# A change to a kernel

A Trainium2 kernel in Tile for eight cores. Each change is traced through the code before it is run; then its result is given, and at the end why.

## The inputs

From the reference program:

~~~python
D_MODEL = 1024
BATCH = 1
SEQ = 1024
DEPTH = 2
GRID_W = 64
CTX_LEN = 256
HEAD_DIM = 64
N_Q_HEADS = 8
N_KV_HEADS = 2
Q_PER_KV = N_Q_HEADS // N_KV_HEADS
ATTN_WIDTH = N_Q_HEADS * HEAD_DIM
KV_WIDTH = N_KV_HEADS * HEAD_DIM
N_FOURIER_GROUPS = 8
FOURIER_GROUP_DIM = 64
FOURIER_WIDTH = N_FOURIER_GROUPS * FOURIER_GROUP_DIM
MIX_WIDTH = ATTN_WIDTH + FOURIER_WIDTH
IN_WIDTH = ATTN_WIDTH + 2 * KV_WIDTH + FOURIER_WIDTH
WINDOW = 128
BLOCK = 128
FFN_HIDDEN = -(-8 * D_MODEL // (3 * 256)) * 256
ROPE_THETA = 10000.0
ROPE_PAIRS_PER_AXIS = HEAD_DIM // 4
RMS_EPS = 1e-6
N_MOD = 6
NEG_INF = -1e30
kernel_name = 'hybrid_fourier_windowed_gqa_dit_block'
_drawn_inputs = setup_float32
def setup_float32(seed: int = 0) -> dict:
    key = jax.random.key(0)
    ks = jax.random.split(key, 17)
    f32 = jnp.float32
    D = D_MODEL
    def nrm(k, shape, s):
        return jax.random.normal(k, shape, f32) * s
    return {
        'x': nrm(ks[0], (BATCH, SEQ, D), 1.0),
        'c': nrm(ks[1], (BATCH, D), 1.0),
        'ctx': nrm(ks[2], (BATCH, CTX_LEN, D), 1.0),
        'c_ctx': nrm(ks[3], (D,), 1.0),
        'w_ada': nrm(ks[4], (DEPTH, D, N_MOD * D), 0.5 * D ** -0.5),
        'b_ada': nrm(ks[5], (DEPTH, N_MOD * D), 0.02),
        'norm_pre_mix': 1.0 + nrm(ks[6], (DEPTH, D), 0.05),
        'norm_post_mix': 1.0 + nrm(ks[7], (DEPTH, D), 0.05),
        'norm_pre_ffn': 1.0 + nrm(ks[8], (DEPTH, D), 0.05),
        'norm_post_ffn': 1.0 + nrm(ks[9], (DEPTH, D), 0.05),
        'w_in': nrm(ks[10], (DEPTH, D, IN_WIDTH), D ** -0.5),
        'w_out': nrm(ks[11], (DEPTH, MIX_WIDTH, D), MIX_WIDTH ** -0.5),
        'w_fourier': nrm(ks[12], (DEPTH, N_FOURIER_GROUPS, FOURIER_GROUP_DIM, FOURIER_GROUP_DIM), FOURIER_GROUP_DIM ** -0.5),
        'sink': nrm(ks[13], (DEPTH, N_Q_HEADS), 0.5),
        'w_gate': nrm(ks[14], (DEPTH, D, FFN_HIDDEN), D ** -0.5),
        'w_up': nrm(ks[15], (DEPTH, D, FFN_HIDDEN), D ** -0.5),
        'w_down': nrm(ks[16], (DEPTH, FFN_HIDDEN, D), FFN_HIDDEN ** -0.5),
    }
def setup_float32(seed=0):
    import zlib
    import numpy as np
    out = dict(_drawn_inputs(seed))
    spreads = {}
    factors = {'norm_pre_mix': 2.73, 'norm_post_mix': 2.752, 'norm_post_ffn': 2.807, 'sink': 64.0}
    for name, (base, spread) in spreads.items():
        noise = np.random.default_rng([zlib.crc32(name.encode()), seed]).standard_normal(out[name].shape)
        drawn = base * np.exp(spread * noise) if base else spread * noise
        out[name] = __import__('jax').numpy.asarray(drawn.astype(out[name].dtype))
    for name, factor in factors.items():
        out[name] = (out[name] * factor).astype(out[name].dtype)
    return out
def setup_inputs():
    return {k: jnp.asarray(v).astype(jnp.bfloat16) for k, v in setup_float32(0).items()}
~~~

## The kernel

This version passes the check below.

~~~python
import numpy as np
import ml_dtypes
import concourse.bass as bass
from concourse import mybir
from concourse.libnrt import PhysicalAddress, get_dma_mask_from_physical
from concourse.replica_groups import logical_to_physical_core_id
BF = mybir.dt.bfloat16
F32 = mybir.dt.float32
I32 = mybir.dt.int32
AF = mybir.ActivationFunctionType
OP = mybir.AluOpType
AX = mybir.AxisListType
G8 = [list(range(8))]
D, S, C = 1024, 1024, 256
NX, NC = 128, 32
T0 = NX + NC
HID = 2816
NH = HID // 128
EPS = 1e-6
MS = {mybir.EngineType.PE, mybir.EngineType.Activation, mybir.EngineType.DVE}
CT = slice(NX - NC, NX)
ALL = ("core_a", "core_b", "hbm")
O_COS, O_SIN, O_MASK, O_ID, O_SW, O_C64, O_CSC, O_CS = 0, 128, 256, 512, 640, 768, 1024, 1152
NCONST = O_CS + 2048
def input_shard_spec():
    return {
        "x": (None, ALL, None),
        "ctx": (None, ALL, None),
        "w_ada": (None, ALL, None),
        "c": (None, ALL),
        "c_ctx": (ALL,),
    }
def build_consts():
    bf = ml_dtypes.bfloat16
    out = np.zeros((8, 128, NCONST), np.float64)
    p = np.arange(128)
    d = p % 64
    pair = d // 2
    freqs = 10000.0 ** (-np.arange(16, dtype=np.float64) / 16)
    sw = np.zeros((128, 128))
    for i in range(64):
        sw[2 * i + 1, 2 * i] = -1.0
        sw[2 * i, 2 * i + 1] = 1.0
    e = np.arange(64)
    ang64 = 2 * np.pi * ((e[:, None] * e[None, :]) % 64) / 64
    c64 = np.zeros((128, 2, 128))
    for g in range(2):
        sl = slice(64 * g, 64 * g + 64)
        c64[sl, 0, sl] = np.cos(ang64) / 8
        c64[sl, 1, sl] = -np.sin(ang64) / 8
    for r in range(8):
        t = r * 128 + np.arange(128)
        row, col = t // 64, t % 64
        pos = np.where((pair < 16)[:, None], row[None, :], col[None, :])
        ang = pos * freqs[pair % 16][:, None]
        out[r, :, O_COS:O_COS + 128] = np.cos(ang)
        out[r, :, O_SIN:O_SIN + 128] = np.sin(ang)
        q = np.arange(128)
        mp = np.where(q[None, :] >= q[:, None], 0.0, -1e30)
        mn = np.where(q[None, :] <= q[:, None], 0.0, -1e30)
        if r == 0:
            mp[:] = -1e30
        if r == 7:
            mn[:] = -1e30
        out[r, :, O_MASK:O_MASK + 128] = mp
        out[r, :, O_MASK + 128:O_MASK + 256] = mn
        out[r, :, O_ID:O_ID + 128] = np.eye(128)
        out[r, :, O_SW:O_SW + 128] = sw
        out[r, :, O_C64:O_C64 + 256] = c64.reshape(128, 256)
        for a in range(2):
            n = a * 128 + p
            k = r * 32 + np.arange(32)
            ang = 2 * np.pi * ((n[:, None] * k[None, :]) % 256) / 256
            out[r, :, O_CSC + a * 64:O_CSC + a * 64 + 32] = np.cos(ang) / 16
            out[r, :, O_CSC + a * 64 + 32:O_CSC + a * 64 + 64] = np.sin(ang) / 16
        for b in range(8):
            n = b * 128 + p
            ang = 2 * np.pi * ((n[:, None] * t[None, :]) % 1024) / 1024
            o = O_CS + b * 256
            out[r, :, o:o + 128] = np.cos(ang) / 32
            out[r, :, o + 128:o + 256] = np.sin(ang) / 32
    return out.astype(bf)
def kernel(tc, ins, outs):
    nc = tc.nc
    out = outs[0]
    V, A, P, PE, SP = nc.vector, nc.scalar, nc.gpsimd, nc.tensor, nc.sync
    cd = nc.inline_tensor(build_consts(), name="core_consts")
    with (
        tc.sbuf_pool(name="cst", bufs=1) as cst,
        tc.sbuf_pool(name="wts", bufs=1) as wts,
        tc.sbuf_pool(name="chk", bufs=18) as chk,
        tc.sbuf_pool(name="act", bufs=1) as act,
        tc.sbuf_pool(name="tmp", bufs=3) as tmp,
        tc.sbuf_pool(name="two", bufs=2) as two,
        tc.sbuf_pool(name="ring", bufs=4) as ring,
        tc.psum_pool(name="pm", bufs=4) as pm,
        tc.psum_pool(name="pb", bufs=2) as pb,
    ):
        pid_s = SP.partition_id()
        pid_v = V.partition_id()
        pid_o = nc.partition_id()
        start = tc.manual_schedule(engines=MS)
        start.__enter__()
        cc_ = act.tile([128, 2], BF, name="cc")
        A.dma_start(out=cc_[:, 0:1], in_=ins["c"].rearrange("o p -> p o"))
        A.dma_start(out=cc_[:, 1:2], in_=ins["c_ctx"].rearrange("(p o) -> p o", o=1))
        xr = act.tile([128, 1024], BF, name="xr")
        cr = act.tile([128, 1024], BF, name="cr")[CT]
        rows = act.tile([64, 128], BF, name="rows")
        browsx = act.tile([96, 128], BF, name="brows")
        def load_norm(i, nm):
            A.dma_start(out=rows[16 * i:16 * i + 16, :], in_=ins[nm].rearrange("l (k p) -> (l k) p", p=128))
        one = cst.tile([1, 1], F32, name="one")
        P.memset(one[:], 1.0)
        def act_table(func, after):
            junk = tmp.tile([1, 1], F32, name="junk")
            A.activation(junk[:], after, func, scale=0.0, bias=one[:])
        act_table(AF.Silu, one[:])
        A.dma_start(out=browsx[:], in_=ins["b_ada"].rearrange("l (k p) -> (l k) p", p=128))
        load_norm(0, "norm_pre_mix")
        sink = act.tile([128, 16], BF, name="sink")
        P.memset(sink[:], 0.0)
        K = cst.tile([128, O_CS], BF, name="K")
        CS = cst.tile([128, 8, 256], BF, name="CS")
        wf = [cst.tile([128, 4, 128], BF, name=f"wf{l}") for l in range(2)]
        ident = K[:, O_ID:O_ID + 128]
        wdma, hold = [], []
        def wload(eng, o, i):
            ins_ = eng.dma_start(out=o, in_=i)
            wdma.append(ins_)
            if hold:
                tc.add_manual_dep(
                    ins_.ins, hold[-1].ins.name,
                    mybir.DependencyInfo(mybir.DependencyClass.Sync, mybir.DependencyReason.DATA),
                    reason="the exchange goes first")
            if len(wdma) > 3:
                tc.add_manual_dep(
                    ins_.ins, wdma[-4].ins.name,
                    mybir.DependencyInfo(mybir.DependencyClass.Sync, mybir.DependencyReason.DATA),
                    reason="bound the weight loads in flight")
            return ins_
        def load_ada(l, j):
            t = chk.tile([128, 2048], BF, name="chunk")
            wload(SP, t[:], ins["w_ada"][l, :, 2048 * j:2048 * j + 2048])
            return t
        def load_win(l):
            t = wts.tile([128, 8, 1280], BF, name="win")
            for c0, c1, n in ((512, 768, 1), (0, 512, 2), (768, 1280, 2)):
                kn = 8 // n
                for h in range(n):
                    wload(SP, t[:, kn * h:kn * h + kn, c0:c1],
                          ins["w_in"][l, h * kn * 128:(h + 1) * kn * 128, c0:c1].rearrange("(k p) n -> p k n", p=128))
            return t
        def load_wout(l):
            t = wts.tile([128, 8, 1024], BF, name="wout")
            w = ins["w_out"][l]
            for g in range(2):
                wload(SP, t[64 * g:64 * g + 64, 0:4, :],
                      w[256 * g:256 * g + 256, :].rearrange("(j p) n -> p j n", p=64))
            for h in range(2):
                wload(SP, t[:, 4 + 2 * h:6 + 2 * h, :],
                      w[512 + 256 * h:768 + 256 * h, :].rearrange("(k p) n -> p k n", p=128))
            return t
        def load_gu(l, js):
            gu = []
            for j in js:
                pair = []
                for nm in ("w_gate", "w_up"):
                    t = chk.tile([128, 2048], BF, name="chunk")
                    tv = t[:].rearrange("p (k n) -> p k n", k=8)
                    wload(SP, tv, ins[nm][l, :, j * 256:(j + 1) * 256].rearrange("(k p) n -> p k n", p=128))
                    pair.append(tv)
                gu.append(pair)
            return gu
        def load_dn(l):
            dn = []
            for q in range(4):
                part = []
                for k0, kn in ((0, 8), (8, 8), (16, 6)):
                    t = chk.tile([128, 2048], BF, name="chunk")
                    tv = t[:].rearrange("p (k n) -> p k n", k=8)
                    wload(SP, tv[:, 0:kn, :], ins["w_down"][l, k0 * 128:(k0 + kn) * 128, q * 256:(q + 1) * 256]
                          .rearrange("(k p) n -> p k n", p=128))
                    part.append(tv)
                dn.append(part)
            return dn
        adaA = load_ada(0, 0)
        SP.dma_start(out=K[:], in_=cd[bass.ds(pid_s, 1), :, 0:O_CS].rearrange("o p f -> (o p) f"))
        SP.dma_start(out=xr[:], in_=ins["x"][0])
        SP.dma_start(out=cr, in_=ins["ctx"][0])
        win = load_win(0)
        SP.dma_start(out=CS[:], in_=cd[bass.ds(pid_s, 1), :, O_CS:].rearrange("o p (b f) -> (o p) b f", b=8))
        ones = cst.tile([128, 128], BF, name="ones")
        P.memset(ones[:], 1.0)
        onerow = cst.tile([128, 128], BF, name="onerow")
        P.memset(onerow[:], 0.0)
        P.memset(onerow[0:1, :], 1.0)
        qz = cst.tile([128, 8, NX], BF, name="qz")
        P.memset(qz[:], 0.0)
        qzc = cst.tile([128, 2, 4, NC], BF, name="qzc")
        P.memset(qzc[:], 0.0)
        zeros = cst.tile([128, 128], BF, name="zeros")
        P.memset(zeros[:], 0.0)
        for l in range(2):
            P.memset(wf[l][:], 0.0)
        sc = cst.tile([128, 2], BF, name="sc")
        A.activation(sc[:], cc_[:], AF.Silu)
        for i, nm in ((1, "norm_post_mix"), (2, "norm_pre_ffn"), (3, "norm_post_ffn")):
            load_norm(i, nm)
        def nrm(i, l):
            return vecs[:, 16 * i + 8 * l:8 + 16 * i + 8 * l]
        def fill(n):
            t = pm.tile([128, 512], F32, name="mm")
            for _ in range(n):
                PE.matmul(t[:], zeros[:], K[:, 0:512], start=True, stop=True)
        modA = act.tile([128, 16, 2], F32, name="modA")
        evA = act.tile([128, 8, 32], F32, name="evA")
        modB = act.tile([128, 80, 2], F32, name="modB")
        evB = act.tile([128, 8, 160], F32, name="evB")
        mod = cst.tile([128, 96, 2], F32, name="mod")
        def bias(i0, n):
            return vecb[:, i0:i0 + n].unsqueeze(2).broadcast_to([128, n, 2])
        def allgather(dst, src, pat):
            with tc.collective(replica_groups=G8, shared_outs=[dst], sems=1) as cc:
                (recv,) = cc.sems
                inc = cc.remote_dma_broadcast_einops(dst, src, remote_sem=recv, repeat=pat)
                cc.wait_inc(recv, inc, acquire=[dst])
        def mod_add(i0, n, ev, E):
            m = mod[:, i0:i0 + n, :]
            mf = m.rearrange("p a b -> p (a b)")
            if E is V:
                V.tensor_reduce(out=mf, in_=ev.rearrange("p r f -> p f r"), axis=AX.X, op=OP.add)
            else:
                E.tensor_tensor(out=ev[:, 0:4], in0=ev[:, 0:4], in1=ev[:, 4:8], op=OP.add)
                E.tensor_tensor(out=ev[:, 0:2], in0=ev[:, 0:2], in1=ev[:, 2:4], op=OP.add)
                E.tensor_tensor(out=mf, in0=ev[:, 0], in1=ev[:, 1], op=OP.add)
            E.tensor_tensor(out=m, in0=m, in1=bias(i0, n), op=OP.add)
        def mod_prep(l, parts=(0, 1), E=P):
            m = mod[:, 48 * l:48 * l + 48, :]
            r = {"sh1": m[:, 0:8, :], "sh2": m[:, 24:32, :]}
            for nm, isc, ini in ((("gsc1", 8, 0),) if 0 in parts else ()) + ((("gsc2", 32, 2),) if 1 in parts else ()):
                t = cst.tile([128, 8, 2], F32, name=f"{nm}_{l}")
                E.tensor_scalar(out=t[:], in0=m[:, isc:isc + 8, :], scalar1=1.0, scalar2=None, op0=OP.add)
                E.tensor_tensor(out=t[:], in0=t[:], in1=nrm(ini, l).unsqueeze(2).broadcast_to([128, 8, 2]), op=OP.mult)
                r[nm] = t
            if 1 not in parts:
                return r
            for nm, ig, ini in (("gg1", 16, 1), ("gg2", 40, 3)):
                t = cst.tile([128, 8, 2], F32, name=f"{nm}_{l}")
                E.tensor_tensor(out=t[:], in0=m[:, ig:ig + 8, :], in1=nrm(ini, l).unsqueeze(2).broadcast_to([128, 8, 2]), op=OP.mult)
                q = cst.tile([128, 8, 2, 2], BF, name=f"{nm}q_{l}")
                P.memset(q[:], 1.0)
                E.tensor_tensor(out=q[:, :, :, 1], in0=t[:], in1=t[:], op=OP.mult)
                r[nm] = (t, q)
            return r
        def mod_a():
            psA = pm.tile([128, 16, 2], F32, name="mm")
            for i in range(16):
                PE.matmul(psA[:, i, :], adaA[:, 128 * i:128 * i + 128], sc[:], start=True, stop=True)
            V.tensor_copy(out=modA[:], in_=psA[:])
            allgather(evA[:], modA[:].rearrange("p a b -> p (a b)"), "R p f -> S p R f")
        mod_a()
        X = act.tile([128, 8, T0], F32, name="X")
        for h in range(2):
            pt = pm.tile([128, 4, T0], BF, name="mm")
            for k in range(4):
                kk = 4 * h + k
                PE.transpose(pt[:, k, 0:NX], xr[:, kk * 128:(kk + 1) * 128], ident)
                PE.transpose(pt[:, k, NX:T0], cr[:, kk * 128:(kk + 1) * 128], K[CT, O_ID + NX - NC:O_ID + NX])
            V.tensor_copy(out=X[:, 4 * h:4 * h + 4, :], in_=pt[:])
        vecs = cst.tile([128, 64], F32, name="vecs")
        vecb = cst.tile([128, 96], F32, name="vecb")
        pv = pm.tile([128, 256], BF, name="mm")
        PE.transpose(pv[:, 0:96], browsx[:], ident[0:96, 0:96])
        PE.transpose(pv[:, 128:192], rows[:], ident[0:64, 0:64])
        V.tensor_copy(out=vecb[:], in_=pv[:, 0:96])
        V.tensor_copy(out=vecs[:], in_=pv[:, 128:192])
        identf = cst.tile([128, 128], F32, name="identf")
        V.tensor_copy(out=identf[:], in_=ident)
        onesf = cst.tile([128, 128], F32, name="onesf")
        P.memset(onesf[:], 1.0)
        def colzero(ps, n, first=True):
            PE.matmul(ps[:, 0:n], zeros[:], ones[:, 0:n], start=first, stop=not first)
        def colsum(ps, j, t, rx, rc):
            w = rx.shape[-1]
            PE.matmul(ps[:, j:j + w], t[:, 0:NX], rx, start=False, stop=False)
            if rc is not None:
                PE.matmul(ps[:, 3 + j:3 + j + w], t[:, NC:T0], rc, start=False, stop=False)
        epsc = cst.tile([128, 1], F32, name="epsc")
        P.memset(epsc[:], EPS)
        def rsqrt(dst, src, scale):
            s_ = tmp.tile([128, 2], F32, name="rq_s")
            w = src.shape[-1]
            A.activation(s_[:, 0:w], src, AF.Sqrt, scale=scale, bias=epsc[:])
            V.reciprocal(out=dst, in_=s_[:, 0:w])
            return s_
        def bcast(ps, r, ctx):
            dg = two.tile([128, T0], F32, name="dg")
            V.tensor_scalar(out=dg[:, 0:NX], in0=identf[:], scalar1=r[:, 0:1], scalar2=None, op0=OP.mult)
            if ctx:
                V.tensor_scalar(out=dg[:, NX:T0], in0=identf[:, CT], scalar1=r[:, 1:2], scalar2=None, op0=OP.mult)
            t = T0 if ctx else NX
            PE.matmul(ps[:, 0:t], onesf[:], dg[:, 0:t], start=True, stop=True)
            return ps
        def norm_k(h, k, rb, t, g, s):
            tn = ring.tile([128, T0], F32, name="tn")
            V.tensor_tensor(out=tn[:, 0:t], in0=X[:, k, 0:t], in1=rb[:, 0:t], op=OP.mult)
            A.activation(h[:, k, 0:NX], tn[:, 0:NX], AF.Identity, bias=s[:, k, 0:1], scale=g[:, k, 0:1])
            if t > NX:
                P.tensor_scalar(out=h[:, k, NX:T0], in0=tn[:, NX:T0], scalar1=g[:, k, 1:2], scalar2=s[:, k, 1:2],
                                op0=OP.mult, op1=OP.add)
        def norm_mod(rb, t, g, s):
            h = act.tile([128, 8, T0], BF, name="h")
            for k in range(8):
                norm_k(h, k, rb, t, g, s)
            return h
        sxx = act.tile([128, 2], F32, name="sxx")
        P.memset(sxx[:], 1.0)
        sqj = act.tile([128, 8, T0], BF, name="yg")[:].rearrange("p a b -> p (a b)")[:, 0:1024]
        A.activation(sqj, xr[:], AF.Square, scale=1.0 / 32, accum_out=sxx[:, 0:1])
        A.activation(sqj[CT, :], cr, AF.Square, scale=1.0 / 32, accum_out=sxx[CT, 1:2])
        r0 = tmp.tile([128, 2], F32, name="rcol")
        s0 = rsqrt(r0[:], sxx[:], 1.0)
        act_table(AF.Exp, s0[0:1, 0:1])
        rb0 = pb.tile([128, 2, 512], F32, name="big")
        fill(4)
        bcast(rb0[:, 0], r0, True)
        fill(8)
        mod_add(0, 16, evA[:], V)
        mp = mod_prep(0, (0,), V)
        h = norm_mod(rb0[:, 0], T0, mp["gsc1"], mp["sh1"])
        A.dma_start(out=sink[0:1, :], in_=ins["sink"].rearrange("l h -> (l h)").unsqueeze(0))
        for l in range(2):
            for g in range(2):
                A.dma_start(out=wf[l][64 * g:64 * g + 64, :, 64 * g:64 * g + 64],
                            in_=ins["w_fourier"][l].rearrange("(q g) c d -> g c q d", g=2)[g])
        FA = [cst.tile([128, 4, 256], BF, name=f"FA{l}") for l in range(2)]
        def fourier_channel(l):
            for s in range(2):
                ps = pm.tile([128, 4, 128], F32, name="mm")
                PE.matmul(ps[:], K[:, O_C64 + 128 * s:O_C64 + 128 * s + 128], wf[l][:], start=True, stop=True)
                (A.copy if s else V.tensor_copy)(out=FA[l][:, :, 128 * s:128 * s + 128], in_=ps[:])
        start.__exit__(None, None, None)
        def resid(l, t, ytiles, gg, nxt, table):
            ctx = t == T0
            gt, gq = gg
            yg = act.tile([128, 8, T0], BF, name="yg")
            st = pm.tile([128, 6], F32, name="mm")
            colzero(st, 6)
            pend = []
            def sums():
                o, sq, xy = pend.pop(0)
                colsum(st, 0, sq, gq[:, o, 0, :], gq[:, o, 1, :] if ctx else None)
                colsum(st, 2, xy, ones[:, 0:1], ones[:, 0:1] if ctx else None)
            for o in range(8):
                py = ytiles(o)
                if o > 1:
                    sums()
                sq = tmp.tile([128, T0], BF, name="sq")
                A.activation(sq[:, 0:t], py[:, 0:t], AF.Square)
                V.tensor_scalar(out=yg[:, o, 0:NX], in0=py[:, 0:NX], scalar1=gt[:, o, 0:1], scalar2=None, op0=OP.mult)
                if ctx:
                    V.tensor_scalar(out=yg[:, o, NX:T0], in0=py[:, NX:T0], scalar1=gt[:, o, 1:2], scalar2=None, op0=OP.mult)
                xy = tmp.tile([128, T0], BF, name="xy")
                V.tensor_tensor(out=xy[:, 0:t], in0=yg[:, o, 0:t], in1=X[:, o, 0:t], op=OP.mult)
                pend.append((o, sq, xy))
            sums()
            fill(2)
            sums()
            colzero(st, 6, False)
            m = tmp.tile([128, 2, 3], F32, name="mcol")
            r1 = tmp.tile([128, 2], F32, name="rcol")
            s1 = tmp.tile([128, 2], F32, name="rq_s")
            A.activation(s1[:], st[:, 0:6:3], AF.Sqrt, scale=1.0 / D, bias=epsc[:])
            rbt = pb.tile([128, 2, 512], F32, name="big")
            r1b, r2b = rbt[:, 0], rbt[:, 1]
            stv = st[:].rearrange("p (a b) -> p a b", a=2)
            V.tensor_scalar(out=m[:, :, 1], in0=stv[:, :, 1], scalar1=1.0 / D, scalar2=None, op0=OP.mult)
            V.tensor_scalar(out=m[:, :, 2], in0=stv[:, :, 2], scalar1=2.0 / D, scalar2=None, op0=OP.mult)
            V.reciprocal(out=r1[:], in_=s1[:])
            a = tmp.tile([128, 2], F32, name="acol")
            r2 = tmp.tile([128, 2], F32, name="rcol")
            for c in range(2 if ctx else 1):
                V.scalar_tensor_tensor(out=a[:, c:c + 1], in0=m[:, c, 1:2], scalar=r1[:, c:c + 1], in1=m[:, c, 2:3], op0=OP.mult, op1=OP.add)
                V.scalar_tensor_tensor(out=sxx[:, c:c + 1], in0=a[:, c:c + 1], scalar=r1[:, c:c + 1], in1=sxx[:, c:c + 1], op0=OP.mult, op1=OP.add)
            fill(5)
            bcast(r1b, r1, ctx)
            cw = 2 if ctx else 1
            s2 = rsqrt(r2[:, 0:cw], sxx[:, 0:cw], 1.0)
            fill(2)
            bcast(r2b, r2, ctx)
            fill(12)
            g, sh = nxt
            h = act.tile([128, 8, T0], BF, name="h")
            r1s = two.tile([128, T0], BF, name="r1s")
            A.copy(out=r1s[:, 0:t], in_=r1b[:, 0:t])
            act_table(table, s2[0:1, 0:1])
            def upd(k, eng):
                yr = tmp.tile([128, T0], BF, name="yr")
                V.tensor_tensor(out=yr[:, 0:t], in0=yg[:, k, 0:t], in1=r1s[:, 0:t], op=OP.mult)
                eng.tensor_tensor(out=X[:, k, 0:t], in0=yr[:, 0:t], in1=X[:, k, 0:t], op=OP.add)
            def nk(k):
                norm_k(h, k, r2b, t, g, sh)
            upd(2, P)
            upd(0, V)
            upd(1, V)
            nk(0)
            upd(5, P)
            nk(1)
            nk(2)
            upd(3, V)
            nk(3)
            upd(7, P)
            upd(4, V)
            nk(4)
            nk(5)
            upd(6, V)
            nk(6)
            nk(7)
            return h
        def layer(l, win, wout, gu, dn, mp, h):
            ctxq = l == 0
            t = T0 if ctxq else NX
            wl = win
            pay1 = act.tile([128, 320], BF, name="pay1")
            pay2 = act.tile([128, 640], BF, name="pay2")
            ev1 = act.tile([128, 10, 320], BF, name="ev1")
            ev2 = act.tile([128, 8, 640], BF, name="ev2")
            nu = 640 if ctxq else 512
            P.memset(ev1[:, 0, 0:256], 0.0)
            P.memset(ev1[:, 9, 0:256], 0.0)
            if True:
                with tc.collective(replica_groups=G8, shared_outs=[ev1[:, 1:9, :], ev2[:, :, 0:nu]], sems=2) as cc:
                    pk = pm.tile([128, T0], F32, name="mm")
                    pvv = pm.tile([128, 128], F32, name="mm")
                    pvc = pm.tile([128, NC], F32, name="mm")
                    for k in range(8):
                        f = dict(start=(k == 0), stop=(k == 7))
                        PE.matmul(pk[:], wl[:, k, 512:640], h[:, k, :], **f)
                        PE.matmul(pvv[:], h[:, k, 0:NX], wl[:, k, 640:768], **f)
                        PE.matmul(pvc[:], wl[:, k, 640:768], h[:, k, NX:T0], **f)
                    ksb = tmp.tile([128, NX], BF, name="ksb")
                    A.copy(out=ksb[:], in_=pk[:, 0:NX])
                    V.tensor_copy(out=pay1[:, 256:288], in_=pk[:, NX:T0])
                    psw = pm.tile([128, NX], F32, name="mm")
                    PE.matmul(psw[:], K[:, O_SW:O_SW + 128], ksb[:], start=True, stop=True)
                    A.copy(out=pay1[:, 128:256], in_=pvv[:])
                    V.tensor_copy(out=pay1[:, 288:320], in_=pvc[:])
                    t1 = two.tile([128, NX], BF, name="kt1")
                    V.tensor_tensor(out=t1[:], in0=ksb[:], in1=K[:, O_COS:O_COS + 128], op=OP.mult)
                    t2 = two.tile([128, NX], BF, name="kt2")
                    V.tensor_tensor(out=t2[:], in0=psw[:], in1=K[:, O_SIN:O_SIN + 128], op=OP.mult)
                    V.tensor_tensor(out=pay1[:, 0:128], in0=t1[:], in1=t2[:], op=OP.add)
                    inc1 = cc.remote_dma_broadcast_einops(ev1[:, 1:9, :], pay1[:], remote_sem=cc.sems[0], repeat="R p f -> S p R f")
                    pq = pb.tile([128, 4, 256], F32, name="big")
                    for j in range(4):
                        for k in range(8):
                            PE.matmul(pq[:, j, 0:t], wl[:, k, 128 * j:128 * j + 128], h[:, k, 0:t], start=(k == 0), stop=(k == 7))
                    qsb = act.tile([128, 4, T0], BF, name="qsb")
                    qd = qsb[:].rearrange("p (a b) c -> p a b c", b=2)
                    for g in range(2):
                        for b in range(2):
                            src = pq[64 * b:64 * b + 64, 2 * g:2 * g + 2, 0:t]
                            dst = qd[64 * g:64 * g + 64, :, b, 0:t]
                            if b:
                                V.tensor_scalar(out=dst, in0=src, scalar1=0.125, scalar2=None, op0=OP.mult)
                            else:
                                A.mul(out=dst, in_=src, mul=0.125)
                    if ctxq:
                        for g in range(2):
                            gs = slice(64 * g, 64 * g + 64)
                            V.tensor_copy(out=qzc[gs, g], in_=qsb[gs, :, NX:T0])
                    pu = pm.tile([128, 512], F32, name="mm")
                    for k in range(8):
                        PE.matmul(pu[:], h[:, k, 0:NX], wl[:, k, 768:1280], start=(k == 0), stop=(k == 7))
                    A.copy(out=pay2[:, 0:512], in_=pu[:])
                    if ctxq:
                        pc = pm.tile([128, 4, NC], F32, name="mm")
                        for j in range(4):
                            for k in range(8):
                                PE.matmul(pc[:, j, :], wl[:, k, 768 + 128 * j:896 + 128 * j], h[:, k, NX:T0], start=(k == 0), stop=(k == 7))
                        V.tensor_copy(out=pay2[:, 512:640], in_=pc[:].rearrange("p a b -> p (a b)"))
                    inc2 = cc.remote_dma_broadcast_einops(ev2[:, :, 0:nu], pay2[:, 0:nu], remote_sem=cc.sems[1], repeat="R p f -> S p R f")
                    cc.wait_inc(cc.sems[0], inc1, acquire=[ev1[:, 1:9, :]])
                    w2 = cc.wait_inc(cc.sems[1], inc2, acquire=[ev2[:, :, 0:nu]])
                hold.append(w2)
                if l == 0:
                    adaB = [load_ada(0, 1), load_ada(0, 2)] + [load_ada(1, j) for j in range(3)]
                    wout = load_wout(0)
                    gu = load_gu(0, range(NH // 2))
                else:
                    gu = gu + load_gu(1, range(len(gu), NH // 2))
                dn = load_dn(l)
                pqs = pm.tile([128, 4, NX], F32, name="mm")
                PE.matmul(pqs[:], K[:, O_SW:O_SW + 128], qsb[:, :, 0:NX], start=True, stop=True)
                qt = act.tile([128, 4, NX], BF, name="qt")
                q1 = act.tile([128, 4, NX], BF, name="q1")
                cosb = K[:, O_COS:O_COS + 128].unsqueeze(1).broadcast_to([128, 4, NX])
                sinb = K[:, O_SIN:O_SIN + 128].unsqueeze(1).broadcast_to([128, 4, NX])
                V.tensor_tensor(out=q1[:], in0=qsb[:, :, 0:NX], in1=cosb, op=OP.mult)
                V.tensor_tensor(out=qt[:], in0=pqs[:], in1=sinb, op=OP.mult)
                for g in range(2):
                    gs = slice(64 * g, 64 * g + 64)
                    V.tensor_tensor(out=qz[gs, 4 * g:4 * g + 4, :], in0=qt[gs], in1=q1[gs], op=OP.add)
                if l == 0:
                    fourier_channel(0)
                    fourier_channel(1)
                fill(6)
                mixT = act.tile([128, 8, T0], BF, name="mixT")
                nb = act.tile([128, 2, 256], BF, name="nb")
                V.tensor_copy(out=nb[:, 0:1, :], in_=ev1[:, bass.ds(pid_v, 1), 0:256])
                V.tensor_copy(out=nb[:, 1:2, :], in_=ev1[:, bass.ds(pid_v + 2, 1), 0:256])
                vcT = act.tile([128, 2, 128], BF, name="vcT")
                V.tensor_copy(out=vcT[:].rearrange("p a (r c) -> p (a r) c", r=4), in_=ev1[:, 1:9, 288:320])
                vc = act.tile([128, 2, 128], BF, name="vc")
                vblk = [nb[:, 0, 128:256], nb[:, 1, 128:256], vc[:, 0, :], vc[:, 1, :], pay1[:, 128:256]]
                PT = act.tile([128, 5120], BF, name="hid")[:].rearrange("p (b h q) -> p b h q", b=5, h=8)
                ngm = act.tile([128, 8], F32, name="ngm")
                rsm = act.tile([128, 8], F32, name="rsm")
                Ps, ps_ = {}, {}
                def scores(hd):
                    ps = ps_[hd] = pb.tile([128, 1024], F32, name="big")
                    q_ = qz[:, hd, :]
                    PE.matmul(ps[:, 0:256], q_, nb[:, :, 0:128], start=True, stop=False)
                    PE.matmul(ps[:, 0:256], ident, K[:, O_MASK:O_MASK + 256], start=False, stop=True)
                    PE.matmul(ps[:, 256:512], q_, ev1[:, 1:9, 256:288], start=True, stop=True)
                    PE.matmul(ps[:, 512:640], q_, pay1[:, 0:128], start=True, stop=True)
                    PE.matmul(ps[:, 640:641], onerow[:], sink[:, 8 * l + hd:8 * l + hd + 1], start=True, stop=True)
                def softmax(hd):
                    ps = ps_.pop(hd)
                    V.tensor_reduce(out=ngm[:, hd:hd + 1], in_=ps[:, 0:641], axis=AX.X, op=OP.max, negate=True)
                    Pm = Ps[hd] = tmp.tile([128, 642], BF, name="Pm")
                    A.activation(Pm[:, 0:641], ps[:, 0:641], AF.Exp, bias=ngm[:, hd:hd + 1], accum_out=rsm[:, hd:hd + 1])
                def flip(hd):
                    pt = pm.tile([128, 5, NX], BF, name="mm")
                    Pm = Ps.pop(hd)
                    for b in range(5):
                        PE.transpose(pt[:, b, :], Pm[:, b * 128:(b + 1) * 128], ident)
                    V.tensor_copy(out=PT[:, :, hd, :], in_=pt[:])
                fs = {}
                fo = {}
                def four_t(q):
                    pt = pm.tile([128, 256], F32, name="mm")
                    for r in range(8):
                        PE.matmul(pt[:], ev2[:, r, q * 128:(q + 1) * 128], CS[:, r, :], start=(r == 0), stop=(r == 7))
                    ts = fs[q] = tmp.tile([128, 256], BF, name="fts")
                    A.copy(out=ts[:], in_=pt[:])
                def four_c(q):
                    if q == 0:
                        fo["pf"] = pm.tile([128, 4, NX], F32, name="mm")
                    pf, ts = fo["pf"], fs.pop(q)
                    PE.matmul(pf[:, q, :], FA[l][:, q, 0:128], ts[:, 0:128], start=True, stop=False)
                    PE.matmul(pf[:, q, :], FA[l][:, q, 128:256], ts[:, 128:256], start=False, stop=True)
                if ctxq:
                    sk = act.tile([128, 8, NC], BF, name="sk")
                    V.tensor_copy(out=sk[:], in_=sink[:, 0:8].unsqueeze(2).broadcast_to([128, 8, NC]))
                    rcx = act.tile([128, 2, 64], BF, name="rcx")
                    PTc = act.tile([128, 2, 2, 128], BF, name="PTc")
                    pcs = []
                    uc = act.tile([128, 1024], BF, name="cr")[:].rearrange("p (q a c) -> p q a c", q=4, a=2)
                    ysb = act.tile([128, 2, 4, 256], BF, name="ysb")
                def ctx_scores(g):
                    ps = pm.tile([128, 257], F32, name="mm")
                    PE.matmul(ps[:, 0:256], qzc[:, g].rearrange("p a b -> p (a b)"), ev1[:, 1:9, 256:288], start=True, stop=True)
                    PE.matmul(ps[:, 256:257], sk[:, 4 * g:4 * g + 4, :].rearrange("p a b -> p (a b)"), ones[:, 0:1], start=True, stop=True)
                    nm = tmp.tile([128, 1], F32, name="nmc")
                    rs = tmp.tile([128, 1], F32, name="rsc")
                    V.tensor_reduce(out=nm[:], in_=ps[:], axis=AX.X, op=OP.max, negate=True)
                    pc_ = two.tile([128, 258], BF, name="pc_")
                    A.activation(pc_[:, 0:257], ps[:], AF.Exp, bias=nm[:], accum_out=rs[:])
                    V.reciprocal(out=rs[:], in_=rs[:])
                    V.tensor_copy(out=rcx[:, g, :], in_=rs[:].broadcast_to([128, 64]))
                    pcs.append(pc_)
                def ctx_flip(g):
                    pt = pm.tile([128, 2, 128], BF, name="mm")
                    for a in range(2):
                        PE.transpose(pt[:, a, :], pcs[g][:, a * 128:(a + 1) * 128], ident)
                    V.tensor_copy(out=PTc[:, g], in_=pt[:])
                def ctx_channel(a):
                    py = pb.tile([128, 4, 256], F32, name="big")
                    for q in range(4):
                        PE.matmul(py[:, q, :], uc[:, q, a, :], FA[l][:, q, :], start=True, stop=True)
                    if a:
                        V.tensor_copy(out=ysb[:, a], in_=py[:])
                    else:
                        A.copy(out=ysb[:, a], in_=py[:])
                if ctxq:
                    for q in range(4):
                        P.tensor_copy(out=uc[:, q].rearrange("p a (r c) -> p (a r) c", r=4),
                                      in_=ev2[:, :, 512 + 32 * q:544 + 32 * q])
                scores(0)
                softmax(0)
                scores(1)
                softmax(1)
                pvt = pm.tile([128, 2, 128], BF, name="mm")
                for a in range(2):
                    PE.transpose(pvt[:, a, :], vcT[:, a, :], ident)
                V.tensor_copy(out=vc[:], in_=pvt[:])
                for i in range(8):
                    if i == 7:
                        fill(3)
                    flip(i)
                    if i + 2 < 8:
                        scores(i + 2)
                        softmax(i + 2)
                    if 2 <= i <= 5:
                        four_t(i - 2)
                    if 3 <= i <= 6:
                        four_c(i - 3)
                    if ctxq and i == 4:
                        psB = pm.tile([128, 80, 2], F32, name="mm")
                        for c in range(80):
                            PE.matmul(psB[:, c, :], adaB[c // 16][:, 128 * (c % 16):128 * (c % 16) + 128], sc[:], start=True, stop=True)
                        V.tensor_copy(out=modB[:], in_=psB[:])
                        allgather(evB[:], modB[:].rearrange("p a b -> p (a b)"), "R p f -> S p R f")
                    if ctxq and i in (4, 5):
                        ctx_scores(i - 4)
                    if ctxq and i in (6, 7):
                        ctx_flip(i - 6)
                    if i == 5:
                        act_table(AF.Sqrt, one[:])
                    if i == 6:
                        V.tensor_copy(out=mixT[:, 4:8, 0:NX], in_=fo["pf"][:])
                rec = act.tile([128, 8], F32, name="rec")
                V.reciprocal(out=rec[:], in_=rsm[:])
                rx = act.tile([128, 4, 2, 64], BF, name="rx")
                V.tensor_copy(out=rx[:], in_=rec[:].rearrange("p (g j) -> p j g", g=2).unsqueeze(3).broadcast_to([128, 4, 2, 64]))
                if ctxq:
                    ctx_channel(0)
                    ctx_channel(1)
                fill(2 if ctxq else 4)
                prb = pm.tile([128, 4, NX], F32, name="mm")
                for j in range(4):
                    PE.matmul(prb[:, j, :], rx[:, j].rearrange("p g d -> p (g d)"), ident, start=True, stop=True)
                rbs = act.tile([128, 1024], BF, name="xr")[:].bitcast(F32).rearrange("p (j q) -> p j q", j=4)
                A.copy(out=rbs, in_=prb[:])
                for g in range(2):
                    gs = slice(64 * g, 64 * g + 64)
                    pav = pm.tile([128, 4, NX], F32, name="mm")
                    for b in range(5):
                        PE.matmul(pav[gs], vblk[b][:, gs], PT[:, b, 4 * g:4 * g + 4, :], start=(b == 0), stop=(b == 4))
                    V.tensor_tensor(out=mixT[gs, 0:4, 0:NX], in0=pav[gs], in1=rbs[gs], op=OP.mult)
                if ctxq:
                    pfc = pm.tile([128, 4, NC], F32, name="mm")
                    for q in range(4):
                        for a in range(2):
                            for s in range(2):
                                PE.matmul(pfc[:, q, :], ysb[:, a, q, 128 * s:128 * s + 128],
                                          K[:, O_CSC + 64 * a + 32 * s:O_CSC + 64 * a + 32 * s + 32],
                                          start=(a == 0 and s == 0), stop=(a == 1 and s == 1))
                    V.tensor_copy(out=mixT[:, 4:8, NX:T0], in_=pfc[:])
                    pr = pm.tile([128, 128], F32, name="mm")
                    for g in range(2):
                        PE.matmul(pr[64 * g:64 * g + 64], rcx[:, g, :], ident, start=True, stop=True)
                    prs = act.tile([128, 8, NC], BF, name="sk")[:].rearrange("p a b -> p (a b)").bitcast(F32)
                    A.copy(out=prs, in_=pr[:])
                    pa = pm.tile([128, 128], F32, name="mm")
                    for g in range(2):
                        gs = slice(64 * g, 64 * g + 64)
                        for a in range(2):
                            PE.matmul(pa[gs], vc[:, a, gs], PTc[:, g, a, :], start=(a == 0), stop=(a == 1))
                    V.tensor_tensor(out=mixT[:, 0:4, NX:T0], in0=pa[:].rearrange("p (j c) -> p j c", j=4),
                                    in1=prs.rearrange("p (j c) -> p j c", j=4), op=OP.mult)
            if l == 0:
                mod_add(16, 80, evB[:], P)
                mp = mod_prep(0)
            def ymix(o, wo=wout, m=mixT, t=t):
                py = pm.tile([128, T0], F32, name="mm")
                for n, k in enumerate((4, 5, 6, 7, 0, 1, 2, 3)):
                    PE.matmul(py[:, 0:t], wo[:, k, o * 128:(o + 1) * 128], m[:, k, 0:t], start=(n == 0), stop=(n == 7))
                return py
            hf = resid(l, t, ymix, mp["gg1"], (mp["gsc2"], mp["sh2"]), AF.Silu)
            if l == 0:
                win = load_win(1)
                wout = load_wout(1)
                mp1 = mod_prep(1)
            if l == 1:
                xt_ = act.tile([128, 8, 160], F32, name="evB")[:].rearrange("p a b -> p (a b)")
                gb_ = act.tile([128, 2, 4, 256], BF, name="ysb")[:].rearrange("p a b c -> p (a b c)")
                dk_ = act.tile([128, 1024], BF, name="cr")
                for k in range(8):
                    P.tensor_scalar(out=dk_[:, 128 * k:128 * k + 128], in0=ident, scalar1=mp["gg2"][0][:, k, 0:1], scalar2=None, op0=OP.mult)
            def final_prep(k):
                sl = slice(128 * k, 128 * k + 128)
                pt = pm.tile([128, 2, 128], F32, name="mm")
                PE.matmul(pt[:, 0, :], ones[:], dk_[:, sl], start=True, stop=True)
                PE.transpose(pt[:, 1, :], X[:, k, 0:NX], identf[:])
                A.copy(out=gb_[:, sl], in_=pt[:, 0, :])
                V.tensor_copy(out=xt_[:, sl], in_=pt[:, 1, :])
            hid = act.tile([128, 5120], BF, name="hid")[:, 0:NH * T0].rearrange("p (i t) -> p i t", i=NH)
            for i in range(NH):
                wg, wu = gu[i // 2]
                cs = slice((i % 2) * 128, (i % 2) * 128 + 128)
                pg = pb.tile([128, 2, 512], F32, name="big")
                order = [(k, w) for k in range(8) for w in range(2)] if i == 0 else [(k, w) for w in range(2) for k in range(8)]
                for k, w in order:
                    PE.matmul(pg[:, w, 0:t], (wg, wu)[w][:, k, cs], hf[:, k, 0:t], start=(k == 0), stop=(k == 7))
                sg = tmp.tile([128, T0], BF, name="sg")
                A.activation(sg[:, 0:t], pg[:, 0, 0:t], AF.Silu)
                V.tensor_tensor(out=hid[:, i, 0:t], in0=sg[:, 0:t], in1=pg[:, 1, 0:t], op=OP.mult)
                if l == 1 and 8 <= i < 16:
                    final_prep(i - 8)
            act_table(AF.Sqrt, one[:])
            def yffn(o, dn=dn, t=t):
                py = pm.tile([128, T0], F32, name="mm")
                for i in range(NH):
                    PE.matmul(py[:, 0:t], dn[o // 2][i // 8][:, i % 8, (o % 2) * 128:(o % 2) * 128 + 128], hid[:, i, 0:t],
                              start=(i == 0), stop=(i == NH - 1))
                return py
            if l == 0:
                gg2 = mp["gg2"]
                gu = load_gu(1, range(4))
                return win, wout, gu, None, mp1, resid(l, t, yffn, gg2, (mp1["gsc1"], mp1["sh1"]), AF.Exp)
            yg = act.tile([128, 8, T0], BF, name="yg")[:].rearrange("p a b -> p (a b)")
            ss = tmp.tile([128, 8], F32, name="ss")
            ygt = X[:].rearrange("p a b -> p (a b)")
            for q in range(4):
                sl = slice(256 * q, 256 * q + 256)
                py = pm.tile([128, 256], F32, name="mm")
                for i in range(NH):
                    PE.matmul(py[:], hid[:, i, 0:NX], dn[q][i // 8][:, i % 8, :], start=(i == 0), stop=(i == NH - 1))
                A.activation(yg[:, sl], py[:], AF.Square, accum_out=ss[:, q:q + 1])
                if q == 3:
                    A.activation(ss[:, 5:6], ss[:, 3:4], AF.Sqrt, scale=1.0 / D, bias=ss[:, 4:5])
                V.tensor_tensor(out=ygt[:, sl], in0=py[:], in1=gb_[:, sl], op=OP.mult)
                if q == 2:
                    V.tensor_reduce(out=ss[:, 4:5], in_=ss[:, 0:3], axis=AX.X, op=OP.add)
                    V.tensor_scalar(out=ss[:, 4:5], in0=ss[:, 4:5], scalar1=1.0 / D, scalar2=EPS, op0=OP.mult, op1=OP.add)
            V.reciprocal(out=ss[:, 6:7], in_=ss[:, 5:6])
            mine = act.tile([128, 1024], BF, name="xr")
            for q in range(4):
                sl = slice(256 * q, 256 * q + 256)
                V.scalar_tensor_tensor(out=mine[:, sl], in0=ygt[:, sl], scalar=ss[:, 6:7], in1=xt_[:, sl], op0=OP.mult, op1=OP.add)
            return mine
        with tc.manual_schedule(engines=MS):
            st_ = layer(0, win, None, None, None, mp, h)
            mine = layer(1, *st_)
        wslot = wts.tile([128, 8, 1024], BF, name="wout")
        halves = [wslot[:, 0:4, :].rearrange("p a b -> p (a b)").rearrange("p (r f) -> p r f", r=8),
                  wslot[:, 4:8, :].rearrange("p a b -> p (a b)").rearrange("p (r f) -> p r f", r=8)]
        with tc.collective(replica_groups=G8, shared_outs=halves, sems=2) as cc:
            for arm in tc.SwitchCoreId([mybir.EngineType.Pool]):
                rank = arm.logical % 8
                base = arm.logical - rank
                phys = [logical_to_physical_core_id(base + r, arm.node_id_4) for r in range(8)]
                masks = [get_dma_mask_from_physical(p, phys[0]) for p in phys]
                if rank == 0:
                    cc.wait_entry_barrier(synchronizes=halves)
                    for hh in range(2):
                        cc.wait_inc(cc.sems[hh], sum(bin(m).count("1") for m in masks[1:]), acquire=[halves[hh]])
                else:
                    to = PhysicalAddress.from_phys(phys[0], node_id=arm.node_id_4)
                    for hh in range(2):
                        cc.remote_dma(halves[hh][:, rank, :], mine[:, 512 * hh:512 * hh + 512], remote_sem=cc.sems[hh],
                                      pid=to.pnc, routing_id=to.rid, dma_engine_mask=masks[rank])
        with tc.If(pid_o == 0):
            for hh in range(2):
                cs = slice(512 * hh, 512 * hh + 512)
                (SP, A)[hh].dma_start(out=out[0, 0:128, cs], in_=mine[:, cs])
            for hh in range(2):
                for r in range(1, 8):
                    eng = SP if r % 2 == 0 else A
                    eng.dma_start(out=out[0, r * 128:(r + 1) * 128, 512 * hh:512 * hh + 512], in_=halves[hh][:, r, :])
~~~

## The check

Each version is built for the chip and then run in the instruction-level simulator with its race detector on. The run must end, and the outputs must be finite and agree with the reference within bounds. A version can fail by a data race, a semaphore race, a deadlock, NaN or inf, wrong values, a read of memory that it has not written, or a refusal by the build. The simulator fills memory that was never written with NaN and refuses most reads of bytes that still belong to an earlier tile. Tile gives a tile its slot at its first write; tiles of one tag take their slots in the order in which the code first writes them, while other ready work may be reordered; a deadlock over slots is found when the kernel is built.

## Change 1, to the kernel above

~~~diff
--- before.py
+++ after.py
@@ -286,14 +286,13 @@
             PE.matmul(ps[:, j:j + w], t[:, 0:NX], rx, start=False, stop=False)
             if rc is not None:
                 PE.matmul(ps[:, 3 + j:3 + j + w], t[:, NC:T0], rc, start=False, stop=False)
-        epsc = cst.tile([128, 1], F32, name="epsc")
-        P.memset(epsc[:], EPS)
+        nhalf = cst.tile([128, 2], F32, name="nhalf")
+        P.memset(nhalf[:], -0.5)
         def rsqrt(dst, src, scale):
+            w = src.shape[-1]
             s_ = tmp.tile([128, 2], F32, name="rq_s")
-            w = src.shape[-1]
-            A.activation(s_[:, 0:w], src, AF.Sqrt, scale=scale, bias=epsc[:])
-            V.reciprocal(out=dst, in_=s_[:, 0:w])
-            return s_
+            V.tensor_scalar(out=s_[:, 0:w], in0=src, scalar1=scale, scalar2=EPS, op0=OP.mult, op1=OP.add)
+            P.tensor_tensor(out=dst, in0=s_[:, 0:w], in1=nhalf[:, 0:w], op=OP.pow)
         def bcast(ps, r, ctx):
             dg = two.tile([128, T0], F32, name="dg")
             V.tensor_scalar(out=dg[:, 0:NX], in0=identf[:], scalar1=r[:, 0:1], scalar2=None, op0=OP.mult)
@@ -320,8 +319,8 @@
         A.activation(sqj, xr[:], AF.Square, scale=1.0 / 32, accum_out=sxx[:, 0:1])
         A.activation(sqj[CT, :], cr, AF.Square, scale=1.0 / 32, accum_out=sxx[CT, 1:2])
         r0 = tmp.tile([128, 2], F32, name="rcol")
-        s0 = rsqrt(r0[:], sxx[:], 1.0)
-        act_table(AF.Exp, s0[0:1, 0:1])
+        rsqrt(r0[:], sxx[:], 1.0)
+        act_table(AF.Exp, one[:])
         rb0 = pb.tile([128, 2, 512], F32, name="big")
         fill(4)
         bcast(rb0[:, 0], r0, True)
@@ -347,6 +346,7 @@
             yg = act.tile([128, 8, T0], BF, name="yg")
             st = pm.tile([128, 6], F32, name="mm")
             colzero(st, 6)
+            act_table(table, one[:])
             pend = []
             def sums():
                 o, sq, xy = pend.pop(0)
@@ -357,7 +357,7 @@
                 if o > 1:
                     sums()
                 sq = tmp.tile([128, T0], BF, name="sq")
-                A.activation(sq[:, 0:t], py[:, 0:t], AF.Square)
+                A.activation(sq[:, 0:t], py[:, 0:t], AF.Square, scale=1.0 / 32)
                 V.tensor_scalar(out=yg[:, o, 0:NX], in0=py[:, 0:NX], scalar1=gt[:, o, 0:1], scalar2=None, op0=OP.mult)
                 if ctx:
                     V.tensor_scalar(out=yg[:, o, NX:T0], in0=py[:, NX:T0], scalar1=gt[:, o, 1:2], scalar2=None, op0=OP.mult)
@@ -370,14 +370,12 @@
             colzero(st, 6, False)
             m = tmp.tile([128, 2, 3], F32, name="mcol")
             r1 = tmp.tile([128, 2], F32, name="rcol")
-            s1 = tmp.tile([128, 2], F32, name="rq_s")
-            A.activation(s1[:], st[:, 0:6:3], AF.Sqrt, scale=1.0 / D, bias=epsc[:])
+            rsqrt(r1[:], st[:, 0:6:3], 1.0)
             rbt = pb.tile([128, 2, 512], F32, name="big")
             r1b, r2b = rbt[:, 0], rbt[:, 1]
             stv = st[:].rearrange("p (a b) -> p a b", a=2)
-            V.tensor_scalar(out=m[:, :, 1], in0=stv[:, :, 1], scalar1=1.0 / D, scalar2=None, op0=OP.mult)
+            V.tensor_copy(out=m[:, :, 1], in_=stv[:, :, 1])
             V.tensor_scalar(out=m[:, :, 2], in0=stv[:, :, 2], scalar1=2.0 / D, scalar2=None, op0=OP.mult)
-            V.reciprocal(out=r1[:], in_=s1[:])
             a = tmp.tile([128, 2], F32, name="acol")
             r2 = tmp.tile([128, 2], F32, name="rcol")
             for c in range(2 if ctx else 1):
@@ -386,7 +384,7 @@
             fill(5)
             bcast(r1b, r1, ctx)
             cw = 2 if ctx else 1
-            s2 = rsqrt(r2[:, 0:cw], sxx[:, 0:cw], 1.0)
+            rsqrt(r2[:, 0:cw], sxx[:, 0:cw], 1.0)
             fill(2)
             bcast(r2b, r2, ctx)
             fill(12)
@@ -394,7 +392,6 @@
             h = act.tile([128, 8, T0], BF, name="h")
             r1s = two.tile([128, T0], BF, name="r1s")
             A.copy(out=r1s[:, 0:t], in_=r1b[:, 0:t])
-            act_table(table, s2[0:1, 0:1])
             def upd(k, eng):
                 yr = tmp.tile([128, T0], BF, name="yr")
                 V.tensor_tensor(out=yr[:, 0:t], in0=yg[:, k, 0:t], in1=r1s[:, 0:t], op=OP.mult)
@@ -617,8 +614,6 @@
                         ctx_scores(i - 4)
                     if ctxq and i in (6, 7):
                         ctx_flip(i - 6)
-                    if i == 5:
-                        act_table(AF.Sqrt, one[:])
                     if i == 6:
                         V.tensor_copy(out=mixT[:, 4:8, 0:NX], in_=fo["pf"][:])
                 rec = act.tile([128, 8], F32, name="rec")
@@ -700,7 +695,6 @@
                 V.tensor_tensor(out=hid[:, i, 0:t], in0=sg[:, 0:t], in1=pg[:, 1, 0:t], op=OP.mult)
                 if l == 1 and 8 <= i < 16:
                     final_prep(i - 8)
-            act_table(AF.Sqrt, one[:])
             def yffn(o, dn=dn, t=t):
                 py = pm.tile([128, T0], F32, name="mm")
                 for i in range(NH):
@@ -721,12 +715,12 @@
                     PE.matmul(py[:], hid[:, i, 0:NX], dn[q][i // 8][:, i % 8, :], start=(i == 0), stop=(i == NH - 1))
                 A.activation(yg[:, sl], py[:], AF.Square, accum_out=ss[:, q:q + 1])
                 if q == 3:
-                    A.activation(ss[:, 5:6], ss[:, 3:4], AF.Sqrt, scale=1.0 / D, bias=ss[:, 4:5])
+                    V.tensor_scalar(out=ss[:, 5:6], in0=ss[:, 3:4], scalar1=1.0 / D, scalar2=ss[:, 4:5], op0=OP.mult, op1=OP.add)
+                    P.tensor_tensor(out=ss[:, 6:7], in0=ss[:, 5:6], in1=nhalf[:, 0:1], op=OP.pow)
                 V.tensor_tensor(out=ygt[:, sl], in0=py[:], in1=gb_[:, sl], op=OP.mult)
                 if q == 2:
                     V.tensor_reduce(out=ss[:, 4:5], in_=ss[:, 0:3], axis=AX.X, op=OP.add)
                     V.tensor_scalar(out=ss[:, 4:5], in0=ss[:, 4:5], scalar1=1.0 / D, scalar2=EPS, op0=OP.mult, op1=OP.add)
-            V.reciprocal(out=ss[:, 6:7], in_=ss[:, 5:6])
             mine = act.tile([128, 1024], BF, name="xr")
             for q in range(4):
                 sl = slice(256 * q, 256 * q + 256)
~~~

### Trace

1. The hunks, in order.
- Constants: `epsc` [128,1] leaves pool `cst`; `nhalf` [128,2] F32, filled with -0.5, enters.
- `rsqrt`: Sqrt on ScalarE plus a VectorE reciprocal become a VectorE multiply-add into `rq_s` and a GpSimd `pow` into `dst`; the return value goes.
- Start: `s0` goes; the Exp table load is fed from `one`.
- `resid`, top: a table load after `colzero(st, 6)`.
- `resid`, loop: Square gains `scale=1.0 / 32`.
- `resid`, statistics: `s1` and its reciprocal go, `rsqrt(r1[:], st[:, 0:6:3], 1.0)` enters; `m[:, :, 1]` becomes a plain copy.
- `resid`, second root: `s2` goes, as does the later table load.
- `layer`: the two Sqrt table loads go.
- Tail: `ss[:, 5:6]` on VectorE and `ss[:, 6:7]` on GpSimd replace Sqrt and reciprocal.

2. Names. Does anything still read `epsc`, `s0`, `s1` or `s2`? The uses of `epsc` were in `rsqrt` and the `s1` activation, both replaced. `s0` and `s2` fed only table loads, now fed by `one`. `nhalf` is a local of `kernel`, reached by closure in `rsqrt` and in `layer`, and `P.memset(nhalf[:], -0.5)` fills both columns before the first call. All resolved.

3. Operand legality. `V.tensor_scalar(out=s_[:, 0:w], in0=src, scalar1=scale, scalar2=EPS, ...)` reads SBUF `sxx` or PSUM `st`. VectorE may read PSUM, with one tensor input here. `st[:, 0:6:3]` picks columns 0 and 3, so `w` is 2 and the output is [128,2]. The GpSimd instruction reads `s_` and `nhalf[:, 0:w]` and writes `r0`, `r1`, `r2` or `ss`, all in SBUF, all F32, equal widths 2, 2, 1 or 2, and 1. The Trainium skill's PSUM page bars GpSimd from PSUM; no GpSimd operand lies there, because the VectorE step brings `st` out first. Whether GpSimd's `tensor_tensor` takes `pow` the Trainium skill does not say; nothing printed refuses it, so this stays a residual uncertainty.

4. Values at the start. `sxx` is 1.0 everywhere, then column 0 gets the mean square of `xr` (scale 1/32, so squares over 1024), and rows 96 to 127 of column 1 get that of `cr`. The new form yields (sxx + 1e-6)^-0.5, which is the old 1/sqrt(1.0*sxx + EPS). The base is positive, so no NaN.

5. Values in `resid`. With scale 1/32, `sq` is py²/1024. This is an exact power of two, so the bf16 rounding is the same relative to before. `colsum(st, 0, sq, gq[:, o, 0, :], ...)` has `w` = 2: column 0 sums 1·sq, column 1 sums gt²·sq. Both now carry 1/D.
Column 0: previously scale 1/D at the Sqrt, now scale 1.0; equal. Column 1: previously multiplied by 1/D into `m`, now copied; equal. Column 2 is `xy`, which comes from `yg` and `X` and not from `sq`, and keeps 2/D. Columns 3, 4, 5 repeat this for the context. Is any reader of `sq` left with the wrong scale? Only `sums()` reads it. The scaling is consistent.

6. Layer 1, no context. Column 3 receives only `colzero`, with `start=True` over six columns, so it is 0. Then s_ = 1e-6 and r1 column 1 = 1000: finite, and not used because `range(2 if ctx else 1)` and `bcast(..., False)` touch column 0 only. `stv[:, :, 1]` column 4 is likewise a written zero. No unwritten PSUM is read.
For `r2`, `cw` = 1 writes column 0 only and `bcast` reads column 0 only.

7. Order around the statistics. The removed ScalarE read of `st` took a wait on PE with it; the new VectorE read needs the same wait on the last `colzero(st, 6, False)`, and Tile generates it from the tracked access. `V.scalar_tensor_tensor(... scalar=r1[:, c:c + 1] ...)` now reads a GpSimd result, another tracked cross-engine dependence. `sxx` is updated by VectorE before the second `rsqrt` reads it on VectorE. A race over `st` between engines needs an untracked access, and none was added.

8. Slots. `rq_s` has 3 slots in `tmp`: s_ at the start, then two per `resid`. The fourth takes the first's slot once GpSimd's pow at the start has read it, which precedes everything in layer 0 that needs `h`. `rcol` is first written by GpSimd now: r0, r1, r2, then r1 again. r1 precedes r2 by data (r1 to `a` to `sxx` to s_ to r2). The next r1 reuses r0's slot, whose `bcast` reads are long issued. `junk` also has 3 slots and no reader. `rbt` and `st` are taken as before.

9. Can GpSimd stall in a cycle? It is outside `MS`, so its work is ordered by readiness. At the start it might stand behind a wait for `evA`; that arrival needs each core's `modA`, copied by VectorE in `mod_a()` before the `rsqrt` of r0. PE has likewise issued those matmuls before `bcast`. So a stall there can only delay r0. In layer 0 the mix `resid` already needs `mp["gg1"]`, which GpSimd makes from `evB`; the pow of r1 needs data later than that, and nothing GpSimd needs for `evB` depends on r1. In layer 1, `dk_` and the pows have no mutual need. No loop of waits appears.

10. Table loads. Under `MS` ScalarE keeps code order. Silu is loaded at the top of the mix `resid`, after layer work ends its Exp calls; between it and the FFN come Square, copy and Identity. Exp is loaded at the top of the FFN `resid`, after the last Silu. The Trainium skill's ScalarE page says loads are normally inserted before every activation needing one, and that cheap functions sit in every set. An early or missing dummy load therefore costs time only. `one` is set by memset before the first call.

11. Tail. At q = 2, `ss[:, 4:5]` becomes sum(ss0..2)/D + EPS. At q = 3, ScalarE's accumulator writes `ss[:, 3:4]`, VectorE forms ss3/D + ss4 into ss5 with an immediate and a [128,1] F32 pointer, and GpSimd writes ss6. The final `scalar_tensor_tensor` reads ss6 afterwards. Here Square has no scale, and 1/D is applied once. Value equal to the old 1/sqrt.

12. Weighing. Scaling, widths, first writes and slots all close. The riskiest new access is the GpSimd `pow` reading `s_` and writing `r1` between two VectorE steps; it is closed by both being SBUF tiles written by `V.tensor_scalar` and `P.memset(nhalf[:], -0.5)`, with Tile ordering the reads. What remains open is acceptance of `pow` on GpSimd, a refusal at build if it fails. The forecast is a pass.

Verdict before the run: it passes the check (chance of passing: 84 in 100).

### Result

The version passed the check.

## Why change 1 passed

A near version was refused by the build:

~~~text
AssertionError: tensor_scalar on nc.gpsimd: op0=add and op1=pow must each be one of bypass, add, subtract, mult, max, min, is_equal, is_gt, is_ge, is_le, is_lt, the Pool engine's TENSOR_SCALAR op set (neuron-cc: NCC_IXCG966 "Instruction engine check failed (Pool)"; a bit-vector op pair is a Vector-engine-only form there, NCC_IBIR766). not_equal and the bit-vector ops run on nc.vector.tensor_scalar; divide, pow, mod and abs_max on neither engine's tensor_scalar
~~~

From that version to this one:

~~~diff
--- before.py
+++ after.py
@@ -287,11 +287,11 @@
             if rc is not None:
                 PE.matmul(ps[:, 3 + j:3 + j + w], t[:, NC:T0], rc, start=False, stop=False)
+        nhalf = cst.tile([128, 2], F32, name="nhalf")
+        P.memset(nhalf[:], -0.5)
         def rsqrt(dst, src, scale):
-            if scale == 1.0:
-                P.tensor_scalar(out=dst, in0=src, scalar1=EPS, scalar2=-0.5, op0=OP.add, op1=OP.pow)
-                return
-            s_ = tmp.tile([128, 2], F32, name="rq_s")[:, 0:src.shape[-1]]
-            P.tensor_scalar(out=s_, in0=src, scalar1=scale, scalar2=EPS, op0=OP.mult, op1=OP.add)
-            P.tensor_scalar(out=dst, in0=s_, scalar1=-0.5, scalar2=None, op0=OP.pow)
+            w = src.shape[-1]
+            s_ = tmp.tile([128, 2], F32, name="rq_s")
+            V.tensor_scalar(out=s_[:, 0:w], in0=src, scalar1=scale, scalar2=EPS, op0=OP.mult, op1=OP.add)
+            P.tensor_tensor(out=dst, in0=s_[:, 0:w], in1=nhalf[:, 0:w], op=OP.pow)
         def bcast(ps, r, ctx):
             dg = two.tile([128, T0], F32, name="dg")
@@ -717,5 +717,5 @@
                 if q == 3:
                     V.tensor_scalar(out=ss[:, 5:6], in0=ss[:, 3:4], scalar1=1.0 / D, scalar2=ss[:, 4:5], op0=OP.mult, op1=OP.add)
-                    P.tensor_scalar(out=ss[:, 6:7], in0=ss[:, 5:6], scalar1=-0.5, scalar2=None, op0=OP.pow)
+                    P.tensor_tensor(out=ss[:, 6:7], in0=ss[:, 5:6], in1=nhalf[:, 0:1], op=OP.pow)
                 V.tensor_tensor(out=ygt[:, sl], in0=py[:], in1=gb_[:, sl], op=OP.mult)
                 if q == 2:
~~~

The place most likely to break was the inverse square root moved onto GpSimd. The line that keeps it legal is `P.tensor_tensor(out=dst, in0=s_[:, 0:w], in1=nhalf[:, 0:w], op=OP.pow)`: the exponent is a tensor, `nhalf`, so the instruction is not a `tensor_scalar`. The near version wrote `P.tensor_scalar(out=dst, in0=src, scalar1=EPS, scalar2=-0.5, op0=OP.add, op1=OP.pow)`, and the build refused exactly that pair, "op0=add and op1=pow". By the same message its other two `pow` lines, in the scaled branch of `rsqrt` and for `ss[:, 6:7]`, break the same rule. The rule comes from the message: `pow` is outside the Pool `tensor_scalar` set and is on "neither engine's tensor_scalar". That `tensor_tensor` accepts `pow` is shown by this version's pass.

A second barrier sits in the same lines. `rsqrt(r1[:], st[:, 0:6:3], 1.0)` hands over a PSUM source, which the near version's first branch would have read on GpSimd. The PSUM page forbids that; no run shows the build reaching that call. Here `V.tensor_scalar(out=s_[:, 0:w], in0=src, ...)` reads `st` on VectorE and leaves GpSimd only SBUF.

The values agree because `scale=1.0 / 32` squares to 1/D, replacing the factor dropped from `m[:, :, 1]` and from the root.

On a chip. No chip run of this version is shown, and a pass in the simulator leaves that open.

The trace in hindsight. The forecast was right. Step 3 decided it: it kept PSUM away from GpSimd and left open whether `tensor_tensor` takes `pow`; the pass settles that for the build and simulator. Steps 5, 6 and 11 recount correctly.

Step 8 holds: each `resid` calls `rsqrt` twice and so makes two `rq_s`, and the fourth takes the first's slot. r0, r1 and r2 fill the three `rcol` slots, and the next r1 is the fourth and takes r0's.

On step 9, where GpSimd "might stand behind a wait for `evA`": `cc.wait_inc` itself only declares the count and holds no engine, and later accesses of `evA` on this core wait for it. Those are on VectorE, in `mod_add(0, 16, evA[:], V)`, so these accesses put no such wait before the pow of r0. Step 9's conclusion, that no loop of waits appears, stands: the run ended.

To carry over. When a root or power moves to GpSimd, check the op against the op set of that exact instruction form, since `pow` is refused in `tensor_scalar` yet accepted in `tensor_tensor`, and check that no call hands GpSimd a PSUM source.
